# A change to a kernel

A Trainium2 kernel in Tile. Each change is traced through the code before it is run; then its result is given, and at the end why.

## The inputs

From the reference program:

~~~python
D_MODEL = 1024
BATCH = 1
SEQ = 256
DEPTH = 2
DEC_BATCH = 1
DEC_SEQ = 1024
PAST_LEN = 512
GRID_W = 64
N_REC = (DEPTH + 1) // 2
N_ATT = DEPTH // 2
POOL_WIDTH = D_MODEL // 2
POOL_WINDOWS = (2, 4, 8, 16)
POOL_GROUPS = len(POOL_WINDOWS)
POOL_GROUP_DIM = POOL_WIDTH // POOL_GROUPS
REC_WIDTH = D_MODEL // 2
REC_HEAD_DIM = 128
REC_HEADS = REC_WIDTH // REC_HEAD_DIM
CHUNK = 16
REC_IN_WIDTH = 2 * POOL_WIDTH + 5 * REC_WIDTH
REC_OUT_IN = POOL_WIDTH + REC_WIDTH
ATT_HEAD_DIM = 128
ATT_HEADS = D_MODEL // ATT_HEAD_DIM
ATT_KV_HEADS = 2
ATT_WIDTH = ATT_HEADS * ATT_HEAD_DIM
KV_WIDTH = ATT_KV_HEADS * ATT_HEAD_DIM
ATT_IN_WIDTH = 2 * ATT_WIDTH + 2 * KV_WIDTH
AXIS_DIM = ATT_HEAD_DIM // 2
Q_BLOCK = 128
ROPE_THETA = 10000.0
EPS = 1e-6
F_MIN = 1e-6
kernel_name = "hybrid_pool_hgrn2_gqa_prefix_diffusion_step"
_drawn_inputs = setup_inputs
def setup_inputs(seed: int = 0) -> dict:
    key = jax.random.key(seed)
    ks = jax.random.split(key, 21)
    f32 = jnp.float32
    def nrm(k, shape, scale):
        return jax.random.normal(k, shape, f32) * scale
    D = D_MODEL
    return {
        "x_prompt": nrm(ks[0], (BATCH, SEQ, D), 1.0),
        "x_sample": nrm(ks[1], (DEC_BATCH, DEC_SEQ, D), 1.0),
        "c": nrm(ks[2], (DEC_BATCH, D), 1.0),
        "state_hgrn": nrm(ks[3], (DEC_BATCH, N_REC, 2, REC_HEADS, REC_HEAD_DIM, REC_HEAD_DIM), 0.5),
        "cache_k": nrm(ks[4], (DEC_BATCH, N_ATT, PAST_LEN, ATT_KV_HEADS, ATT_HEAD_DIM), 1.0),
        "cache_v": nrm(ks[5], (DEC_BATCH, N_ATT, PAST_LEN, ATT_KV_HEADS, ATT_HEAD_DIM), 1.0),
        "c_ctx": nrm(ks[6], (D,), 1.0),
        "ada_w": nrm(ks[7], (DEPTH, D, 3 * D), 0.5 * D ** -0.5),
        "ada_b": nrm(ks[8], (DEPTH, 3 * D), 0.02),
        "norm_pre": 1.0 + nrm(ks[9], (DEPTH, D), 0.05),
        "norm_post": 1.0 + nrm(ks[10], (DEPTH, D), 0.05),
        "rec_w_in": nrm(ks[11], (N_REC, D, REC_IN_WIDTH), D ** -0.5),
        "rec_lb_logits": nrm(ks[12], (N_REC, 2, REC_WIDTH), 0.1),
        "rec_head_norm": 1.0 + nrm(ks[13], (N_REC, REC_HEAD_DIM), 0.05),
        "pool_w": nrm(ks[14], (N_REC, POOL_GROUPS, POOL_GROUP_DIM, POOL_GROUP_DIM), POOL_GROUP_DIM ** -0.5),
        "pool_scale": 1.0 + nrm(ks[15], (N_REC, POOL_WIDTH), 0.05),
        "rec_w_out": nrm(ks[16], (N_REC, REC_OUT_IN, D), REC_OUT_IN ** -0.5),
        "att_w_in": nrm(ks[17], (N_ATT, D, ATT_IN_WIDTH), D ** -0.5),
        "att_q_norm": 1.0 + nrm(ks[18], (N_ATT, ATT_HEAD_DIM), 0.05),
        "att_k_norm": 1.0 + nrm(ks[19], (N_ATT, ATT_HEAD_DIM), 0.05),
        "att_w_out": nrm(ks[20], (N_ATT, ATT_WIDTH, D), ATT_WIDTH ** -0.5),
    }
def setup_inputs(seed=0):
    import zlib
    import numpy as np
    out = dict(_drawn_inputs(seed))
    spreads = {}
    factors = {'state_hgrn': 8.0,
     'norm_post': 2.858,
     'rec_head_norm': 4.735,
     'pool_scale': 5.469,
     'att_q_norm': 8.0}
    for name, (base, spread) in spreads.items():
        noise = np.random.default_rng([zlib.crc32(name.encode()), seed]).standard_normal(out[name].shape)
        drawn = base * np.exp(spread * noise) if base else spread * noise
        out[name] = __import__('jax').numpy.asarray(drawn.astype(out[name].dtype))
    for name, factor in factors.items():
        out[name] = (out[name] * factor).astype(out[name].dtype)
    return out
~~~

## The kernel

This version passes the check below. Parts that the changes do not touch are left out, as marked.

~~~python
from contextlib import ExitStack
import concourse.bass as bass
import concourse.tile as tile
from concourse import mybir
from concourse._compat import with_exitstack
F32 = mybir.dt.float32
F32R = mybir.dt.float32r
I32 = mybir.dt.int32
U8 = mybir.dt.uint8
AF = mybir.ActivationFunctionType
ALU = mybir.AluOpType
AX = mybir.AxisListType
PSUM = bass.MemoryType.PSUM
DRAM = bass.MemoryType.DRAM
P = 128
D = 1024
KC = D // P
LAT = 1024
CTX = 256
TILES = ((0, 512), (512, 512), (1024, 256))
EPS = 1e-6
F_MIN = 1e-6
WINDOWS = (2, 4, 8, 16)
HEADS = 4
LEVELS = (1, 2, 4, 8, 16, 32, 64)
QHEADS = 8
HD = 128
PAST = 512
SCALE = HD ** -0.5
WPRI = 3000
VSPLIT = 7
VLEFT = 1
XC_STEP = 4
X0_STEP = 7
# ... lines 35 to 41 stand in the diff
G_ORDER = (((0,), range(8)), ((2,), range(4)), ((2, 1), range(4, 8)), ((1,), range(4)))
MID_PB = 5
MID_P0 = 5
MID_A2 = 6
MID_PRI = 300
FPRI2 = 2000
POST_US = 3.2
POST_PC = (5.0, 5.0, 2.0)
FIN_ORDER = (((0,), range(8)), ((1, 2), range(2)), ((1,), range(2, 8)), ((2,), range(2, 8)))
# ... lines 51 to 57 stand in the diff
LOAD_AHEAD = 6
GATE_STEP = 2.6
GATE_US = 8.0
WIN_US = 14.0
SPLIT_AHEAD = 3
RSQRT_SEED = float(0x5F3759DF)
@with_exitstack
def kernel_body(
    ctx: ExitStack,
    tc: tile.TileContext,
    xT, cT, ada, ada_b, npre, npost, w0, lb, hnorm, pool_w, pool_s, w0o,
    w1q, w1g, w1o, qn, kn, ck, cv, st, ident_d, masks_d, rope_c, rope_s, edge_d,
    yT, nst, nk, nv,
):
    nc = tc.nc
    V, A, G, T = nc.vector, nc.scalar, nc.gpsimd, nc.tensor
    dma = nc.sync.dma_start
    cp = ctx.enter_context(tc.tile_pool(name="cp", bufs=1))
    dp = ctx.enter_context(tc.tile_pool(name="dp", bufs=1, space=DRAM))
    def const(name, src, shape):
        t = cp.tile(shape, F32, tag=name, name=name)
        dma(t, src)
        return t
    c_raw = const("c_raw", cT, [P, KC, 2])
    ident = const("ident", ident_d, [P, P])
    adab = const("adab", ada_b, [P, 2, 24])
    pre = const("pre", npre, [P, 2, KC])
    lbt = const("lbt", lb, [P, 8])
    late_consts = []
    def later(name, src, shape):
        t = cp.tile(shape, F32, tag=name, name=name)
        late_consts.append((t, src))
        return t
    post = later("post", npost, [P, 2, KC])
    hn = later("hn", hnorm, [P, 1])
    ps_t = later("ps_t", pool_s, [P, 4])
    inv_d = cp.tile([P, 1], F32, tag="inv_d", name="inv_d")
    V.memset(inv_d, 1.0 / D)
# ... lines 96 to 117 left out
    cat_d = [
        [[dp.tile([P, n], F32, tag=f"cat{l}_{k}_{i}", name=f"cat{l}_{k}_{i}") for i, (_, n) in enumerate(TILES)]
         for k in range(KC)] for l in range(2)
    ]
    x1_d = [[dp.tile([P, n], F32, tag=f"x1_{k}_{i}", name=f"x1_{k}_{i}") for i, (_, n) in enumerate(TILES)] for k in range(KC)]
    g_d = [[dp.tile([P, n], F32, tag=f"g_{k}_{i}", name=f"g_{k}_{i}") for i, (_, n) in enumerate(TILES)] for k in range(KC)]
    q_d = [[dp.tile([P, n], F32, tag=f"q_{k}_{i}", name=f"q_{k}_{i}") for i, (_, n) in enumerate(TILES)] for k in range(KC)]
    small = ctx.enter_context(tc.tile_pool(name="small", bufs=3))
    def rsqrt_cols(src, n, scale):
        v = small.tile([P, 16], F32, tag="rs_v", name="rs_v")[:, :n]
        V.tensor_scalar(v, src, scale, EPS, op0=ALU.mult, op1=ALU.add)
# ... lines 129 to 131 left out
        for _ in range(3):
# ... lines 133 to 213 left out
    def prenorm_apply(l, i, xs, pb, hh, hl, tp, ks=range(KC)):
        n = TILES[i][1]
        s = seq_of(i)
        for k in ks:
            t = tp.tile([P, 512], F32, tag="ht", name="ht")[:, :n]
            V.scalar_tensor_tensor(t, xs[k], a_pre[l][:, k, s : s + 1], pb[:, :n], op0=ALU.mult, op1=ALU.mult)
            A.activation(hh[k], t, AF.Identity, bias=mod[l][:, k, s : s + 1])
            V.scalar_tensor_tensor(hl[k], t, mod[l][:, k, s : s + 1], hh[k].bitcast(F32), op0=ALU.add, op1=ALU.subtract)
    def alloc_h(pool, l, lazy=False):
        def high_slot(i, k, dtype=F32R):
            return pool.tile([P, TILES[i][1]], dtype, tag=f"hh{i}_{k}", name=f"hh{l}_{i}_{k}")
        hh = [[None if lazy else high_slot(i, k) for k in range(KC)] for i in range(len(TILES))]
        hl = [[None] * KC for _ in TILES]
        def low_slot(i, k, dtype):
            return pool.tile([P, TILES[i][1]], dtype, tag=f"hl{i}_{k}", name=f"hl{l}_{i}_{k}")
        return hh, hl, low_slot, high_slot
    wp = ctx.enter_context(tc.tile_pool(name="wp", bufs=1))
    def raw_w(src, name="w_raw"):
        raw = wp.tile([P, 512], F32, tag="wr", name=name, bufs=3)
        dma(raw, src)
# ... lines 234 to 244 left out
    hp0_cm = tc.tile_pool(name="hp0", bufs=1)
    hp0 = hp0_cm.__enter__()
    hh, hl, low0, _ = alloc_h(hp0, 0)
    class Issue:
# ... lines 249 to 256 left out
        def run(self):
            while self.tasks or self.fills:
                best = None
                for t in self.tasks:
                    ok = t[0]() if callable(t[0]) else t[0] <= self.clock
                    if ok and (best is None or t[1] < best[1]):
                        best = t
                if best is not None:
                    r = next(best[2], None)
                    if r is None:
                        self.tasks.remove(best)
                    else:
                        best[0] = r if callable(r) else self.clock + r
                    continue
                r = "end"
                while self.fills and r == "end":
                    r = next(self.fills[0], "end")
                    if r == "end":
                        self.fills.pop(0)
                if r == "end" or r == "blocked":
                    later = [t[0] for t in self.tasks if not callable(t[0]) and t[0] > self.clock]
                    if later:
                        self.clock = min(later)
                    elif self.tasks or self.fills:
                        assert r == "end" and not self.tasks, "no task can go on"
    def mm(out, lhsT, rhs, start, stop):
        T.matmul(out, lhsT, rhs, start=start, stop=stop)
        n = 1
        for x in out.shape[1:]:
            n *= x
        iss.spend(max(n, 256) / 2370.0 if lhsT.dtype == F32R else max(n, 128) / 600.0)
    def transpose(out, src):
        T.transpose(out, src, ident)
        iss.spend(0.11)
    def load_half(w, src, half, pri=WPRI, **kw):
        with tc.high_priority(offset=pri):
            raw = raw_w(src[:, half * 512 : (half + 1) * 512])
            hi, lo = split_w(raw, **kw)
        w[0].extend(hi[:, k * P : (k + 1) * P] for k in range(4))
        w[1].extend(lo[:, k * P : (k + 1) * P] for k in range(4))
    def load_w(src, pri=WPRI, **kw):
        w = [], []
# ... lines 299 to 307 stand in the diff
            mm(ps, w[1][k], rh[k], False, k == KC - 1)
            if k < KC - 1:
                yield 0
        done(ps)
        yield 0
    def chunk_fills(chunks, load, first=None):
        w = first[0] if first else load(chunks[0][0])
        for j, (src, cond, tiles) in enumerate(chunks):
            while not cond():
                yield "blocked"
            nxt = load(chunks[j + 1][0]) if j + 1 < len(chunks) else None
            for make in tiles:
                yield from make(w)
            w = nxt
    iss = Issue()
    ch, cl = [[[None] * KC for _ in TILES] for _ in range(2)]
    def cat_split(i, k, raw, lo_eng):
        n = TILES[i][1]
        ch[i][k] = hp0.tile([P, n], F32R, tag=f"hh{i}_{k}", name=f"ch{i}_{k}")
        cl[i][k] = hp0.tile([P, n], F32R, tag=f"hl{i}_{k}", name=f"cl{i}_{k}")
        A.copy(ch[i][k], raw)
        lo_eng.tensor_tensor(cl[i][k], raw, ch[i][k].bitcast(F32), op=ALU.subtract)
    cat_raw, w_mid = [], []
# ... lines 331 to 339 stand in the diff
        masks = rp.tile([P, 7, P], U8, tag="masks", name="masks")
        ORDER = (1, 0, 2)
        seen = set()
        def has(*keys):
            return lambda: all(k in seen for k in keys)
        def r1(tag, i):
            return rp.tile([P, TILES[i][1]], F32, tag=f"{tag}_{i}", name=f"{tag}_{i}")
        def r2(tag, i):
            return rp.tile([P, 2, TILES[i][1]], F32, tag=f"{tag}_{i}", name=f"{tag}_{i}")
        def silu_evac(ps, out):
            A.activation(out, ps, AF.Sigmoid)
            V.tensor_tensor(out, ps, out, op=ALU.mult)
        def halves(ap, h):
            v = ap.rearrange("p (b two h) -> p b two h", two=2, h=h)
            return v[:, :, 0, :], v[:, :, 1, :]
        def cut(t, off, ln, lev):
            x = t[:, 0, off : off + ln]
            gap = t.ap[1][0]
            return bass.AP(x.tensor, x.offset, [list(x.ap[0]), [2 * lev, ln // (2 * lev)], [lev + gap, 2], [1, lev]])
        Q, F, VT, GT, GP, U, GOT = {}, {}, {}, {}, {}, {}, {}
        def levels(h, i):
            n = TILES[i][1]
            nch = n // P
            yield has(("f", h, 1, i), ("out", h - 1, i)) if h else has(("f", h, 1, i))
            q, f = Q[i], F[i]
            k2 = r2("K2", i)
            for d in range(2):
                G.tensor_scalar(k2[:, d, :], f[:, d, :], -1.0, 1.0, op0=ALU.mult, op1=ALU.add)
            kd = r1("KC", i)
            G.tensor_tensor(kd, k2[:, 0, :], k2[:, 1, :], op=ALU.add)
            q2 = r2("Q2", i)
            V.tensor_tensor(q2[:, 0, :], q, f[:, 1, :], op=ALU.mult)
            V.tensor_tensor(q2[:, 1, :], q, f[:, 0, :], op=ALU.mult)
            am = r1("A", i)
            yield KD_US if h else KD0_US
            pl = lv.tile([P, 512], F32, tag="lv", name="lv_d")[:, :n]
            for c in range(nch):
                s = slice(c * P, (c + 1) * P)
                mm(pl[:, s], kd[:, s], q[:, s], True, True)
            A.copy(am, pl)
            tt, off = f, 0
            def kcopy(lev):
                kc = r1("KC", i)
# ... lines 383 to 389 stand in the diff
                    s = slice(c * P, (c + 1) * P)
                    mm(pl[:, s].rearrange("p (b two h) -> p b two h", two=2, h=lev), kc[:, s],
                       cut(q2, c * P, P, lev), True, True)
                nb = n // (2 * lev)
                gap = tt.ap[1][0]
                x = cut(k2, 0, n, lev)
                t0 = tt[:, 0, 1:2]
                tk = bass.AP(t0.tensor, t0.offset, [list(t0.ap[0]), [2, nb], [gap - 1, 2], [0, lev]])
                V.tensor_tensor(x, x, tk, op=ALU.mult)
                if lev < 64:
                    kc = kcopy(2 * lev)
                shp = [P, nb, lev]
                x = halves(q2[:, 1, :], lev)[1]
                V.tensor_tensor(x, x, halves(tt[:, 0, :], 1)[0].to_broadcast(shp), op=ALU.mult)
                x = halves(q2[:, 0, :], lev)[0]
                V.tensor_tensor(x, x, halves(tt[:, 1, :], 1)[1].to_broadcast(shp), op=ALU.mult)
                if lev == 1:
                    t2 = q.rearrange("p (d b) -> p d b", d=2)
                elif lev < 64:
                    t2 = f[:, :, off : off + nb]
                    off += nb
                else:
                    t2 = small.tile([P, 2, 4], F32, tag="tot", name="tot", bufs=6)[:, :, :nb]
                v = tt.rearrange("p d (b two) -> p d b two", two=2)
                V.tensor_tensor(t2, v[:, :, :, 0], v[:, :, :, 1], op=ALU.mult)
                tt = t2
                am_, pl_ = [t_.rearrange("p (c t) -> p c t", t=P) for t_ in (am, pl)]
                if lev >= 32:
                    for r in range(0, P, lev):
                        c0 = r ^ lev
                        A.copy(am_[r : r + lev, :, c0 : c0 + lev], pl_[r : r + lev, :, c0 : c0 + lev])
                else:
                    V.copy_predicated(am_, masks[:, li, :].unsqueeze(1).to_broadcast([P, nch, P]), pl_)
                if lev < 64:
                    yield LEV_US
            GOT[h, i] = (k2, q2, am, tt)
            seen.add(("got", h, i))
        def vtrans(h, i):
# ... lines 428 to 430 left out
            pt = ms.tile([P, 512], F32, tag="ms", name="vtp")[:, :n]
# ... lines 432 to 434 left out
            seen.add(("v", h, i))
        def s_tile(tag):
            return rp.tile([P, P], F32, tag=tag, name=tag, bufs=6 if tag == "SF" else 9)
        def step(s_prev, a_col, u, tag):
            s_new = s_tile(tag)
            with tc.high_priority(offset=FPRI):
                if s_prev is None:
# ... lines 442 to 445 left out
        def out(h, i, sf, sb):
            n = TILES[i][1]
            nch = n // P
            _, q2, am, _ = GOT[h, i]
            yield has(("g", h, i))
            yield lambda: len([x for x in seen if x[0] == "sq"]) < 2
            v, g = VT[i], GT[i]
            seen.add(("sq", h, i))
            po = ms.tile([P, 512], F32, tag="ms", name="po")[:, :n]
            for c in range(nch):
                s = slice(c * P, (c + 1) * P)
                ops = [(v[:, s], am[:, s])]
                if sf[c] is not None:
                    ops.append((sf[c], q2[:, 1, s]))
                if sb[c] is not None:
# ... lines 461 to 467 left out
            seen.add(("out", h, i))
# ... lines 469 to 472 left out
            seen.discard(("sq", h, i))
# ... lines 474 to 476 left out
            pb = ms.tile([P, 512], F32, tag="ms", name="pb")[:, :n]
# ... lines 478 to 482 left out
            seen.add(("g_used", h, i))
        def finish(h):
            sf = [None] * 10
            sb = [None] * 10
            if h:
                yield has(*[("out", h - 1, i) for i in range(3)])
# ... lines 489 to 492 left out
            def update(i, d):
# ... lines 494 to 496 left out
                pt = ms.tile([P, 512], F32, tag="ms", name="kt_p")[:, :n]
# ... lines 498 to 504 left out
                pu = ms.tile([P, 512], F32, tag="ms", name="u_p")[:, :n]
# ... lines 506 to 521 left out
            yield has(("got", h, 1), ("v", h, 1))
            yield FIN_US
            back(1, (yield from update(1, 1)))
            uf1 = rp.tile([P, 512], F32, tag="UF", name="UF")
            A.copy(uf1, (yield from update(1, 0)))
            yield has(("got", h, 0), ("v", h, 0))
            back(0, (yield from update(0, 1)))
            fwd(0, (yield from update(0, 0)))
            yield 1.0
            iss.spawn(1, out(h, 0, sf[0:4], sb[0:4]))
            yield has(("out", h, 0))
# ... lines 533 to 535 left out
            yield has(("got", h, 2), ("v", h, 2))
            tot = GOT[h, 2][3]
            uf = yield from update(2, 0)
            sf[9] = step(None, None, uf[:, 0:P], "SF")
            fin_f = step(sf[9], tot[:, 0, 1:2], uf[:, P : 2 * P], "SF")
            ub = yield from update(2, 1)
# ... lines 542 to 551 left out
        def pool_tail(g):
            w = WINDOWS[g]
            hw = w // 2
            yield has(*[("u", g, i) for i in range(3)])
            u = U[0]
            E_ = G if g else V
            for i in (0, 1, 2):
                n = TILES[i][1]
                src, st_, tog = u[:, pos[i] - hw : pos[i] + n + hw - 1], 1, 0
                span = n + w - 1
                while st_ < w:
                    span -= st_
                    b = rp.tile([P, 528], F32, tag=f"pb{tog}", name=f"pb{tog}")[:, :span]
                    E_.tensor_tensor(b, src[:, :span], src[:, st_ : st_ + span], op=ALU.add)
                    src, st_, tog = b, st_ * 2, 1 - tog
                if i != 1:
                    E_.tensor_tensor(src[:, 0:hw], src[:, 0:hw], edge[:, g, 0:hw], op=ALU.mult)
                if i != 0 and hw > 1:
                    e = src[:, n - hw + 1 : n]
                    E_.tensor_tensor(e, e, edge[:, g, 8 : 8 + hw - 1], op=ALU.mult)
                if g:
                    yield WIN_US
                d = rp.tile([P, 528], F32, tag=f"pb{tog}", name="pd")[:, :n]
                V.scalar_tensor_tensor(
                    d, src[:, :n], 1.0 / w, u[:, pos[i] : pos[i] + n], op0=ALU.mult, op1=ALU.subtract)
                if i == 2:
                    seen.add(("u_used", g))
                yield PT_US
                yield has(("gp", g, i))
                pp = ms.tile([P, 512], F32, tag="ms", name="pp")[:, :n]
                mm(pp, pw_t[:, g, :], d, True, True)
                V.scalar_tensor_tensor(GP[i], pp, ps_t[:, g : g + 1], GP[i], op0=ALU.mult, op1=ALU.mult)
                dma(cat_d[0][g][i], GP[i])
                if g == 0 and i == 0:
                    dma(cat_raw[0], cat_d[0][0][0])
                    cat_split(0, 0, cat_raw[0], G)
                seen.add(("gp_used", g, i))
        MENG = V
        AENG = {mybir.EngineType.PE}
        def modulations():
            for l, jb in ((0, 4), (0, 5), (1, 2), (1, 0), (1, 3), (1, 1)):
                acc = [rp.tile([P, 512], F32, tag=f"macc{s}", name=f"macc{s}") for s in range(2)]
                for k in range(KC):
                    raw = ada_tile(l, jb, k, rp, "ada", 2)
                    for s in range(2):
                        if k == 0:
                            MENG.tensor_scalar(acc[s], raw, sil_c[:, k, s : s + 1], None, op0=ALU.mult)
                        else:
                            MENG.scalar_tensor_tensor(
                                acc[s], raw, sil_c[:, k, s : s + 1], acc[s], op0=ALU.mult, op1=ALU.add)
                    yield MOD_US
                pm = sm.tile([P, 16], F32, tag="sm", name="pm")[:, :8].rearrange("p (j s) -> p j s", s=2)
                for j in range(4):
                    for s in range(2):
                        mm(pm[:, j, s : s + 1], acc[s][:, j * P : (j + 1) * P], one_c, True, True)
                mod_bias(l, jb, pm)
                yield 0.0
# ... lines 609 to 623 stand in the diff
                    F[i] = r2("F", i)
                f = F[i][:, d, :]
                A.activation(f, ps, AF.Sigmoid)
# ... lines 627 to 641 stand in the diff
                silu_evac(ps, GT[i])
                seen.add(("g", h, i))
            cond = has(*[("g_used", h - 1, i) for i in range(3)]) if h else has()
            return w0[24 + h], cond, [pf(24 + h, i, lambda ps, i=i: done(i, ps)) for i in (0, 1, 2)]
        GROUPS = (3, 2, 1, 0)
        def c_u(g):
            def done(i, ps):
                if i == 0:
                    U[0] = rp.tile([P, UW], F32, tag="pu", name="pu")
                    for lo, hi in ((0, 8), (LOFF + LAT, COFF), (COFF + CTX, UW)):
                        G.memset(U[0][:, lo:hi], 0.0)
                A.copy(U[0][:, pos[i] : pos[i] + TILES[i][1]], ps)
                seen.add(("u", g, i))
            cond = has(("u_used", g + 1)) if g < 3 else has()
            return w0[g], cond, [pf(g, i, lambda ps, i=i: done(i, ps)) for i in (0, 1, 2)]
        def c_gp(g):
            def done(i, ps):
                GP[i] = r1("GP", i)
                silu_evac(ps, GP[i])
                seen.add(("gp", g, i))
                if g == 0 and i == 0:
                    raws = [t[:, j, :] for t in [r2(tag, 0) for tag in ("K2", "Q2", "F")] for j in range(2)]
                    raws += [r1(tag, 0) for tag in ("A", "V")]
                    for k in range(1, KC):
                        dma(raws[k], cat_d[0][k][0])
                        cat_split(0, k, raws[k], G)
                    cat_raw.append(raws[0])
                if g == 0 and i == 1:
                    w_mid.append(load_w(w0o[0], act_hi=True))
            cond = has(*[("gp_used", g + 1, i) for i in range(3)]) if g < 3 else has()
            return w0[4 + g], cond, [pf(4 + g, i, lambda ps, i=i: done(i, ps)) for i in (0, 1, 2)]
        SLOT_TAGS = (
            (("K2", 0), ("Q2", 0), ("F", 0), ("K2", 1)),
            (("Q2", 1), ("A", 0), ("A", 1), ("V", 0), ("V", 1), ("G", 0), ("G", 1)),
            (("Q", 0), ("KC", 0), ("KC", 1), ("pu", 2), ("F", 1), ("UF", 1)),
        )
        def ada_load(jb, half):
            raws = []
            for tag, i in SLOT_TAGS[half]:
                if tag in ("K2", "Q2", "F"):
                    t = r2(tag, i)
                    raws += [t[:, 0, :], t[:, 1, :]]
                elif tag in ("pu", "UF"):
                    t = rp.tile([P, i * 512], F32, tag=tag, name=tag)
                    raws += [t[:, x * 512 : (x + 1) * 512] for x in range(i)]
                else:
                    raws.append(r1(tag, i))
            for k in range(KC):
                dma(raws[k], ada[0, k * P : (k + 1) * P, jb * 512 : (jb + 1) * 512])
            return raws
        X = {}
        def x_of(i, k):
            return X[i, k]
        def x_load(i):
            o, n = TILES[i]
            for k in range(KC):
                X[i, k] = low0(i, k, F32)
                dma(X[i, k], xT[:, k, o : o + n])
        def x_squares(i, acc, eng):
            n = TILES[i][1]
            for k in range(KC):
                if k == 0:
                    A.activation(acc, x_of(i, k), AF.Square)
                else:
                    sq = rp.tile([P, 512], F32, tag="sq", name="sq", bufs=2)[:, :n]
                    A.activation(sq, x_of(i, k), AF.Square)
                    eng.tensor_tensor(acc, acc, sq, op=ALU.add)
        def x_cols(i, acc):
            nch = TILES[i][1] // P
            pc = sm.tile([P, 16], F32, tag="sm", name="pc")[:, :nch]
            for c in range(nch):
                mm(pc[:, c : c + 1], acc[:, c * P : (c + 1) * P], inv_d, True, True)
            return rsqrt_cols(pc, nch, 1.0)
        def x_rows(i, y):
            n = TILES[i][1]
            pb = ms.tile([P, 512], F32, tag="ms", name="pb")[:, :n]
# ... lines 718 to 720 left out
        def x_apply(i, pb, ks):
            n = TILES[i][1]
            s = seq_of(i)
            def low(k, t):
                hl[i][k] = low0(i, k, F32R)
                V.scalar_tensor_tensor(
                    hl[i][k], t, mod[0][:, k, s : s + 1], hh[i][k].bitcast(F32), op0=ALU.add, op1=ALU.subtract)
            held = None
            for k in ks:
                t = rp.tile([P, 512], F32, tag="kt", name="ht", bufs=2)[:, :n]
                V.scalar_tensor_tensor(t, x_of(i, k), a_pre[0][:, k, s : s + 1], pb, op0=ALU.mult, op1=ALU.mult)
                A.activation(hh[i][k], t, AF.Identity, bias=mod[0][:, k, s : s + 1])
                if held:
                    low(*held)
                held = (k, t)
            low(*held)
        def mod_rows(jb, raws, pause, ks=range(KC), sums=None):
            pr = lv.tile([P, 512], F32, tag="lv", name="mod_row")[:2]
            for k in ks:
                mm(pr, sil_c[:, k, :], raws[k], k == ks[0], k == ks[-1])
                yield pause
            row = r1("GP", 0)[:2]
            A.copy(row, pr)
            yield 1.0
            pm = sm.tile([P, 16], F32, tag="sm", name="pm")[:, :8].rearrange("p (j s) -> p j s", s=2)
            for j in range(4):
                c = slice(j * P, (j + 1) * P)
                if sums is None:
                    mm(pm[:, j, :], row[:, c], ident[:2, :2], True, True)
                    continue
                for s in range(2):
                    mm(pm[:, j, s : s + 1], row[:, c], ident[:2, s : s + 1], True, False)
                    mm(pm[:, j, s : s + 1], sums[s][:, c], one_c, False, True)
            mod_bias(0, jb, pm)
        def mod_sums(raws, acc, ks):
            for k in ks:
                for s in range(2):
                    if k == ks[0]:
                        V.tensor_scalar(acc[s], raws[k], sil_c[:, k, s : s + 1], None, op0=ALU.mult)
                    else:
                        V.scalar_tensor_tensor(
                            acc[s], raws[k], sil_c[:, k, s : s + 1], acc[s], op0=ALU.mult, op1=ALU.add)
        def small_loads():
            dma(pw_t, pool_w)
            dma(edge, edge_d)
            for t, src in late_consts:
                dma(t, src)
            for li in range(7):
# ... lines 769 to 775 stand in the diff
            r2_ = ada_load(2, 0)
            x_load(1)
            r0_ = ada_load(0, 1)
            acc = rp.tile([P, 512], F32, tag="macc0", name="xacc")
            x_squares(1, acc, V)
            yield from mod_rows(2, r2_, 0.0)
            mod_pre(0, 0)
            lower_bounds()
            for j in range(3):
                load_part(j, 0)
            r3_ = ada_load(3, 0)
            r1_ = ada_load(1, 2)
            load_part(0, 1)
            load_part(1, 1)
            x_load(0)
            x_load(2)
            rows = mod_rows(0, r0_, 0.0)
            for _ in range(XC_STEP):
                yield next(rows)
            y = x_cols(1, acc)
            yield from rows
            pb = x_rows(1, y)
            x_apply(1, pb, range(4))
            yield from mod_rows(3, r3_, 0.0)
            mod_pre(0, 1)
            seen.add("h1a")
            acc0 = rp.tile([P, 512], F32, tag="macc1", name="xacc")
            x_squares(0, acc0, V)
            acc2 = rp.tile([P, 512], F32, tag="macc0", name="xacc")[:, :CTX]
            x_squares(2, acc2, V)
            small_loads()
            yield 1.0
            rows = mod_rows(1, r1_, 0.5)
            for _ in range(X0_STEP):
                yield next(rows)
            ys = [x_cols(0, acc0), x_cols(2, acc2)]
            yield from rows
            x_apply(1, pb, range(4, 8))
            yield 2.0
            seen.add(("h", 1))
            for i, y in zip((0, 2), ys):
                x_apply(i, x_rows(i, y), range(KC))
                yield 2.0
                seen.add(("h", i))
        first = []
        def opening_fill():
            while "h1a" not in seen:
                yield "blocked"
            gens = [make(w) for make, w, _ in parts]
            for j in range(3):
                for _ in range(4):
# ... lines 827 to 830 left out
            while ("h", 1) not in seen:
                yield "blocked"
            for j in range(3):
                yield from gens[j]
# ... lines 835 to 837 left out
        chunks = [c_v(0, (1,)), c_q(0, rest), c_f(0, 0, rest), c_f(0, 1, rest), c_v(0, rest)]
        for h in range(HEADS):
            g = 3 - h
            if h:
                chunks += [c_q(h), c_f(h, 0), c_f(h, 1), c_v(h)]
            chunks += [c_u(g), c_gp(g), c_g(h)] if h < 3 else [c_g(h), c_u(g), c_gp(g)]
            for j, i in enumerate(ORDER):
# ... lines 845 to 850 left out
        iss.fills.append(chunk_fills(chunks, lambda src: load_w(src, act_hi=True), first))
# ... lines 852 to 855 left out
    hp_cm = tc.tile_pool(name="hp1", bufs=1, side="right", reuse_waits="tile")
# ... lines 857 to 859 left out
    def mid_phase(es):
        ent = es.enter_context
        rp = ent(tc.tile_pool(name="rm", bufs=1, reuse_waits="tile"))
        pj = ent(tc.tile_pool(name="m_pj", bufs=4, space=PSUM, reuse_waits="tile"))
        bc = ent(tc.tile_pool(name="m_bc", bufs=2, space=PSUM, reuse_waits="tile"))
        sm = ent(tc.tile_pool(name="m_sm", bufs=1, space=PSUM, reuse_waits="tile"))
        seen = set()
        def has(*keys):
            return lambda: all(k in seen for k in keys)
# ... lines 869 to 892 left out
        def stats(src, n):
            nch = n // P
            pc = sm.tile([P, 16], F32, tag="sm", name="pc")[:, :nch]
            for c in range(nch):
                mm(pc[:, c : c + 1], src[:, c * P : (c + 1) * P], inv_d, True, True)
# ... lines 898 to 904 left out
        def post_chain(i):
# ... lines 906 to 908 left out
            pb = yield from stats(acc[i], n)
# ... lines 910 to 924 left out
            pb = yield from stats(a2, n)
# ... lines 926 to 935 left out
            seen.add(("h", i))
# ... lines 937 to 942 left out
        def po(o, i):
            return lambda w: proj_fill(pj, f"po_{i}_{o}", i, w, ch[i], cl[i], lambda ps: out_done(o, i, ps))
        def pg(o, i):
            return lambda w: proj_fill(pj, f"pg_{i}_{o}", i, w, hh1[i], hl1[i], lambda ps: g_done(o, i, ps))
# ... lines 947 to 949 left out
        for tiles, os in OUT_ORDER:
            chunks += [(w0o[o], has(), [po(o, i) for i in tiles]) for o in os]
        for tiles, os in G_ORDER:
            cond = has(*[("h", i) for i in tiles])
            chunks += [(w1g[o], cond, [pg(o, i) for i in tiles]) for o in os]
        iss.fills.append(chunk_fills(chunks, lambda src: load_w(src, act_hi=True), w_mid))
# ... lines 956 to 959 left out
    kvp = tc.tile_pool(name="kv", bufs=1, reuse_waits="tile")
# ... lines 961 to 973 left out
    def load_block(col):
        whs, wls = [], []
        for kk in range(KC // 2):
            with tc.high_priority(offset=WPRI):
                raw = raw_w(w1q[col, :, kk * 512 : (kk + 1) * 512])
# ... lines 979 to 982 left out
    def tok_steps(ps, i, c, w, ks=range(KC)):
# ... lines 984 to 996 left out
    def phase_b(es):
        ent = es.enter_context
        rp = ent(tc.tile_pool(name="rb", bufs=2, reuse_waits="tile"))
        pj = ent(tc.tile_pool(name="b_pj", bufs=5, space=PSUM, reuse_waits="tile"))
        tr = ent(tc.tile_pool(name="b_tr", bufs=3, space=PSUM, reuse_waits="tile"))
        seen = set()
        def has(*keys):
            return lambda: all(k in seen for k in keys)
# ... lines 1005 to 1013 left out
        def t256(tag, bufs=2):
# ... lines 1015 to 1084 left out
        def block(b):
            def make(i):
                def gen(w):
                    nch = TILES[i][1] // P
                    zs = []
                    ss = small.tile([P, 8], F32, tag="ss", name="ss")[:, : 2 * nch]
                    new = lambda c: pj.tile([P, 512], F32, tag="pj", name=f"tok_{b}_{i}_{c}")[:, :256]
                    begun = [new(c) for c in range(nch)] if i == 1 else []
                    for ks in (range(4), range(4, 6)) if begun else ():
                        for c in range(nch):
                            yield from tok_steps(begun[c], i, c, w, ks)
                    for c in range(nch):
                        ps = begun[c] if begun else new(c)
                        yield from tok_steps(ps, i, c, w, range(6 if begun else 0, KC))
                        z = t256("zr", 8)
                        A.copy(z, ps)
                        sq = t256("sq", 3)
                        A.activation(sq, ps, AF.Square)
                        V.tensor_reduce(
                            ss[:, 2 * c : 2 * c + 2], sq.rearrange("p (h d) -> p h d", d=HD), axis=AX.X, op=ALU.add)
                        zs.append(z)
                        yield 0
                    iss.spawn(b, normed(b, i, zs, ss))
                return gen
            return b, has(), [make(i) for i in (2, 0, 1)]
        def vgen(i, c):
            def gen(w):
                ps = pj.tile([P, 512], F32, tag="pj", name=f"v_{i}_{c}")[:, :256]
                yield from tok_steps(ps, i, c, w)
# ... lines 1114 to 1118 left out
        chunks = [block(b) for b in range(5)] + [(5, has(), [vgen(i, c) for i, c in vwork[:VSPLIT]])]
# ... lines 1120 to 1125 left out
    def phase_c(es):
        ent = es.enter_context
        rp = ent(tc.tile_pool(name="rc", bufs=2, reuse_waits="tile"))
        ss = ent(tc.tile_pool(name="c_s", bufs=4, space=PSUM, reuse_waits="tile"))
        pt_p = ent(tc.tile_pool(name="c_pt", bufs=2, space=PSUM, reuse_waits="tile"))
        po_p = ent(tc.tile_pool(name="c_po", bufs=2, space=PSUM, reuse_waits="tile"))
# ... lines 1132 to 1157 left out
        def unit_setup(hd, parts):
            rows = parts[-1][4] + 1
            u = dict(hd=hd, parts=parts, rows=rows, sps=[])
# ... lines 1161 to 1163 left out
        def score_part(u, x):
            hd = u["hd"]
            qc, gi, ko, kn_, row = u["parts"][x]
# ... lines 1167 to 1177 left out
        def expo_bias(u):
            u["nm"] = u["mx"]
            if u["rows"] == 1:
                u["nm"] = small.tile([P, 1], F32, tag="nm", name="nm")
                V.tensor_reduce(u["nm"], u["mx"][:, : len(u["parts"])], axis=AX.X, op=ALU.max, negate=True)
        def expo_part(u, x):
            qc, gi, ko, kn_, row = u["parts"][x]
# ... lines 1185 to 1187 left out
        def transpose_part(u, x):
            hd = u["hd"]
            if "pth" not in hd:
                if not late:
                    hp_cm.__exit__(None, None, None)
                    rt_cm = tc.tile_pool(name="rt", bufs=2, side="right", reuse_waits="tile")
# ... lines 1194 to 1201 left out
            qc, gi, ko, kn_, row = u["parts"][x]
# ... lines 1203 to 1221 left out
        def low_part(u):
            if u["lo"] is not None:
                u["lo"]()
                u["lo"] = None
        def totals(hd):
# ... lines 1227 to 1240 left out
            rd = dp.tile([n], F32, tag=f"rd{hd['h']}_{hd['i']}", name=f"rd{hd['h']}_{hd['i']}")
# ... lines 1242 to 1253 left out
        def values(hd):
            n, groups = hd["n"], hd["groups"]
            kcs = [(gi, b) for gi, (_, kn_) in enumerate(groups) for b in range(kn_ // P)]
# ... lines 1257 to 1279 left out
        def v_items(i, c):
            def steps():
                ps = po_p.tile([P, 512], F32, tag="po", name=f"v_{i}_{c}")[:, :256]
                yield from tok_steps(ps, i, c, vw)
# ... lines 1284 to 1292 left out
        for j in range(len(work) + 1):
            cur = None
            if j < len(work):
                i, h, x = work[j]
                for i2, h2, _ in work[j : j + LOAD_AHEAD]:
                    if (i2, h2) not in heads:
                        heads[(i2, h2)] = head_setup(i2, h2)
                for i2, h2, _ in work[j : j + SPLIT_AHEAD]:
# ... lines 1301 to 1303 left out
            nt = len(prev["parts"]) if prev else 0
            ns = len(cur["parts"]) if cur else 0
# ... lines 1306 to 1319 left out
            while gated:
                gate_out(gated.pop())
            if prev:
                hd = prev["hd"]
                if (prev["parts"][-1][0] + 1) * P == hd["n"]:
# ... lines 1325 to 1331 left out
        while gated:
# ... lines 1333 to 1341 left out
    def wide(i):
        quad = lambda tag, dt: late[0].tile([P, 4, 512], dt, tag=tag, name=f"{tag}_{i}")
# ... lines 1344 to 1356 left out
    def fin_phase(es):
        ent = es.enter_context
        rp = ent(tc.tile_pool(name="rf", bufs=1, reuse_waits="tile"))
        pj = ent(tc.tile_pool(name="f_pj", bufs=4, space=PSUM, reuse_waits="tile"))
        bc = ent(tc.tile_pool(name="f_bc", bufs=2, space=PSUM, reuse_waits="tile"))
        sm = ent(tc.tile_pool(name="f_sm", bufs=1, space=PSUM, reuse_waits="tile"))
# ... lines 1363 to 1365 left out
        seen = set()
# ... lines 1367 to 1372 left out
        def later_tiles():
# ... lines 1374 to 1377 left out
            for k in range(KC):
                n = TILES[2][1]
                raw = rp.tile([P, n], F32, tag="craw", name="craw", bufs=3)
                hi, lo = [rp.tile([P, n], F32R, tag=f"{t}2_{k}", name=f"{t}2_{k}") for t in ("ch", "cl")]
# ... lines 1382 to 1386 left out
        def gates():
# ... lines 1388 to 1410 left out
            seen.add("gate")
        def post_chain(i):
# ... lines 1413 to 1422 left out
            yield lambda: "gate" in seen
# ... lines 1424 to 1439 left out
        def done(o, i, ps):
            n = TILES[i][1]
            if i < 2:
                y = quads[i][o // 4][:, o % 4, :]
            else:
                y = y2[o // 2][:, o % 2, :]
            ys[i, o] = y
            with tc.high_priority(offset=FPRI2):
                sq = ring("sq", n, 3) if o else ring("acc", n, 2)
                acc.setdefault(i, sq)
                A.activation(sq, ps, AF.Square)
                A.copy(y, ps)
            if o:
                (V if i == 2 else G).tensor_tensor(acc[i], acc[i], sq, op=ALU.add)
            if o == KC - 1:
                iss.spawn(i, post_chain(i))
        def loader(key):
            if w_first:
                return w_first.pop()
            return load_w(w1o[key[0]], act_hi=True, lo_eng=V if key[1] == (2,) else G)
        def po(o, i):
            return lambda w: proj_fill(pj, f"po_{i}_{o}", i, w, fh[i], fl[i], lambda ps: done(o, i, ps))
# ... lines 1462 to 1469 left out
_INS = ["xT", "cT", "ada", "ada_b", "npre", "npost", "w0", "lb", "hnorm", "pool_w", "pool_s", "w0o",
        "w1q", "w1g", "w1o", "qn", "kn", "ck", "cv", "st", "ident", "masks", "rope_c", "rope_s", "edge"]
_OUTS = [("yT", (P, KC, LAT + CTX)), ("nst", (2, HEADS, P, P)), ("nk", (CTX, 256)), ("nv", (CTX, 256))]
def _constants():
# ... lines 1474 to 1483 left out
    col = (t % 64).astype(np.float32)
    inv = np.float32(10000.0) ** (-np.arange(0, 64, 2, dtype=np.float32) / np.float32(64))
    inv = inv.astype(np.float32)
    ang = np.concatenate([row[:, None] * inv[None, :], col[:, None] * inv[None, :]], axis=-1)
# ... lines 1488 to 1499 left out
def _layout(i):
# ... lines 1501 to 1505 left out
    out = {
# ... lines 1507 to 1512 left out
        "w0": cols(f["rec_w_in"][0]),
# ... lines 1514 to 1529 left out
def kernel(**inputs):
    import numpy as np
    import concourse.bacc as bacc
    from concourse.bass_utils import run_bass_kernel_spmd
# ... lines 1534 to 1536 left out
    for name in _INS:
        a = data[name]
        arrays[f"in_{name}"] = a
        args.append(nc.dram_tensor(f"in_{name}", a.shape, mybir.dt.from_np(a.dtype), kind="ExternalInput").ap())
    for name, shape in _OUTS:
        args.append(nc.dram_tensor(f"out_{name}", shape, F32, kind="ExternalOutput").ap())
# ... lines 1543 to 1552 left out
~~~

## The check

Each version is built for the chip and then run in the instruction-level simulator with its race detector on. The run must end, and the outputs must be finite and agree with the reference within bounds. A version can fail by a data race, a semaphore race, a deadlock, NaN or inf, wrong values, a read of memory that it has not written, or a refusal by the build. The simulator fills memory that was never written with NaN and refuses most reads of bytes that still belong to an earlier tile. Tile gives a tile its slot at its first write; tiles of one tag take their slots in the order in which the code first writes them, while other ready work may be reordered; a deadlock over slots is found when the kernel is built. The race detector takes semaphore waits and drains, with what follows from them, as order. Queue order serves between TensorE's matmuls and transposes, except in the row-tile case below; on another engine it does not order a compute instruction's write after an earlier compute instruction's read, whatever the distance. It also counts as data races, when nothing orders them, two engines on one PSUM bank and 32-partition quadrant, reads included; two matmuls from different row tiles of one tiling mode into one bank and quadrant; and two Pool instructions in which different Q7 cores both read or both write the same 16 partitions, the cores being counted from each operand's start partition. A wait on an engine's compute instruction covers its earlier compute instructions. Most reads of SBUF or PSUM bytes last written under another tensor's name are refused, padding included.

## Change 1, to the kernel above

~~~diff
--- before.py
+++ after.py
@@ -35,7 +35,7 @@
 PT_US = 6.5
 KT_US = 1.2
 PB_US = 4
-FIN_US = 2
+FIN_US = 3.2
 VT_US = 1.5
 PC_US = 2.5
 OUT_ORDER = (((0,), range(8)), ((2, 1), range(4)), ((2,), range(4, 8)), ((1,), range(4, 8)))
@@ -51,7 +51,8 @@
 WXB = 10
 FPRI = 300
 KD0_US = 18
-KD_US = 5
+KD_US = 6.5
+L1_US = 2.4
 ROPE_US = 14
 LEV_US = 7
 MOD_US = 6
@@ -299,9 +300,9 @@
         for half in range(2):
             load_half(w, src, half, pri, **kw)
         return w
-    def proj_fill(pool, name, i, w, rh, rl, done):
+    def proj_fill(pool, name, i, w, rh, rl, done, tag="pj"):
         n = TILES[i][1]
-        ps = pool.tile([P, 512], F32, tag="pj", name=name)[:, :n]
+        ps = pool.tile([P, 512], F32, tag=tag, name=name)[:, :n]
         for k in range(KC):
             mm(ps, w[0][k], rh[k], k == 0, False)
             mm(ps, w[0][k], rl[k], False, False)
@@ -331,9 +332,9 @@
     def phase_a(es):
         ent = es.enter_context
         rp = ent(tc.tile_pool(name="ra", bufs=1, reuse_waits="tile"))
-        pj = ent(tc.tile_pool(name="a_pj", bufs=3, space=PSUM, reuse_waits="tile"))
+        pj = ent(tc.tile_pool(name="a_pj", bufs=2, space=PSUM, reuse_waits="tile"))
         lv = ent(tc.tile_pool(name="a_lv", bufs=2, space=PSUM, reuse_waits="tile"))
-        ms = ent(tc.tile_pool(name="a_ms", bufs=2, space=PSUM, reuse_waits="tile"))
+        ms = ent(tc.tile_pool(name="a_ms", bufs=3, space=PSUM, reuse_waits="tile"))
         sm = ent(tc.tile_pool(name="a_sm", bufs=1, space=PSUM, reuse_waits="tile"))
         pw_t = rp.tile([P, 4, P], F32, tag="pw", name="pw_t")
         edge = rp.tile([P, 4, 16], F32, tag="edge", name="edge")
@@ -383,7 +384,7 @@
                 A.copy(kc.rearrange("p (b two h) -> p b two h", two=2, h=lev), cut(k2, 0, n, lev))
                 return kc
             kc = kcopy(1)
-            yield 1.0
+            yield L1_US
             for li, lev in enumerate(LEVELS):
                 pl = lv.tile([P, 512], F32, tag="lv", name=f"lv_{lev}")[:, :n]
                 for c in range(nch):
@@ -609,15 +610,21 @@
             mod_post(0)
             mod_pre(1, 0)
             mod_pre(1, 1)
-        def pf(oc, i, done):
-            return lambda w: proj_fill(pj, f"pj_{oc}_{i}", i, w, hh[i], hl[i], done)
+        def pf(oc, i, done, key=None, spare=False):
+            def make(w):
+                while key is not None and key not in seen:
+                    yield "blocked"
+                yield from proj_fill(ms if spare else pj, f"pj_{oc}_{i}", i, w, hh[i], hl[i], done, "ms" if spare else "pj")
+            return make
+        def after(kind, h, i):
+            return (kind, h - 1, i) if h else None
         def c_q(h, tiles=ORDER):
             def done(i, ps):
                 Q[i] = r1("Q", i)
                 silu_evac(ps, Q[i])
-            cond = has(*[("got", h - 1, i) for i in range(3)]) if h else has(*[("h", i) for i in tiles])
-            return w0[8 + h], cond, [pf(8 + h, i, lambda ps, i=i: done(i, ps)) for i in tiles]
-        def c_f(h, d, tiles=ORDER):
+            cond = has() if h else has(*[("h", i) for i in tiles])
+            return w0[8 + h], cond, [pf(8 + h, i, lambda ps, i=i: done(i, ps), after("got", h, i)) for i in tiles]
+        def c_f(h, d, tiles=ORDER, spare=False):
             col = d * 4 + h
             def done(i, ps):
                 if d == 0:
@@ -627,15 +634,16 @@
                 A.activation(f, f, AF.Identity, bias=lo_b[:, col : col + 1], scale=one_lo[:, col : col + 1])
                 G.tensor_scalar(f, f, F_MIN, 1.0, op0=ALU.max, op1=ALU.min)
                 seen.add(("f", h, d, i))
-            cond = has(*[("got", h - 1, i) for i in range(3)]) if h else has(*[("h", i) for i in tiles])
-            return w0[12 + col], cond, [pf(12 + col, i, lambda ps, i=i: done(i, ps)) for i in tiles]
+            cond = has() if h else has(*[("h", i) for i in tiles])
+            return w0[12 + col], cond, [
+                pf(12 + col, i, lambda ps, i=i: done(i, ps), after("got", h, i), spare) for i in tiles]
         def c_v(h, tiles=ORDER):
             def done(i, ps):
                 VT[i] = r1("V", i)
                 A.copy(VT[i], ps)
                 iss.spawn(2, vtrans(h, i))
-            cond = has(*[("out", h - 1, i) for i in range(3)]) if h else has(*[("h", i) for i in tiles])
-            return w0[20 + h], cond, [pf(20 + h, i, lambda ps, i=i: done(i, ps)) for i in tiles]
+            cond = has() if h else has(*[("h", i) for i in tiles])
+            return w0[20 + h], cond, [pf(20 + h, i, lambda ps, i=i: done(i, ps), after("out", h, i)) for i in tiles]
         def c_g(h):
             def done(i, ps):
                 GT[i] = r1("G", i)
@@ -769,7 +777,7 @@
                 mf = rp.tile([P, 512], F32, tag="GP_1", name="mf")[:, :P]
                 dma(mf, masks_d[:, li, :])
                 G.tensor_scalar(masks[:, li, :], mf, 1.0, 0.0, op0=ALU.mult, op1=ALU.add)
-        parts = [(make, ([], []), src) for src, _, (make,) in (c_q(0, (1,)), c_f(0, 0, (1,)), c_f(0, 1, (1,)))]
+        parts = [(make, ([], []), src) for src, _, (make,) in (c_q(0, (1,)), c_f(0, 0, (1,)), c_f(0, 1, (1,), True))]
         def load_part(j, half):
             load_half(parts[j][1], parts[j][2], half, 0, act_hi=True)
         def opening():
~~~

### Trace

1. Hunks in order.
- `FIN_US` 2 to 3.2, `KD_US` 5 to 6.5, new `L1_US = 2.4`: delays on the issue clock.
- `proj_fill` gains `tag="pj"`, used for its PSUM tile.
- `a_pj` goes from 3 to 2 bufs, `a_ms` from 2 to 3.
- `levels` yields `L1_US` instead of 1.0 after `kcopy(1)`.
- `pf` becomes a generator `make` with `key` and `spare`; new `after(kind, h, i)`.
- `c_q`, `c_f` and `c_v` drop their all-tile condition for h > 0 and wait per tile on `("got", h-1, i)` or `("out", h-1, i)`.
- The third of `parts` is built with `spare=True`, so its PSUM tile is tag "ms".

2. PSUM space. Each tile is at most `[P, 512]` fp32, 2048 bytes, and takes one bank. Before: 3+2+2+1 = 8. After: 2+2+3+1 = 8. The Trainium skill's PSUM page gives 8 banks, so it fits. Each projection still has a bank to itself, so one group's `start` cannot clear another's bits.

3. Are names and arities right? `pf` passes pool, name, i, w, rh, rl, done and then `"ms" if spare else "pj"`; the eighth parameter is `tag`. `phase_a` calls `ms.tile(..., tag="ms")` with the same shape elsewhere. The unpacking `for src, _, (make,) in (...)` needs a list of one, and `tiles=(1,)` gives one. `c_f(0, 1, (1,), True)` binds `spare`. The `po`/`pg` callers in the other phases keep the default "pj". `key`, `done` and `i` are bound per call of `pf`, so there is no late binding.

4. Do the three opening projections still fit, since they are open at once? `opening_fill` makes `gens` for all three parts and carries each through a first portion before `("h", 1)`. Q and F(d=0) take the two "pj" banks, F(d=1) takes one "ms" bank. With h = 0, `after` is not even consulted differently: it returns None, so `make` yields nothing extra and the four-step stepping meets the same yields as before. A third "pj" tile here would have blocked on two slots; `True` on the third part closes that.

5. Can the "ms" bank held by F(d=1) block the opening? The order of "ms" tiles is: `pb = x_rows(1, y)`, then `seen.add("h1a")`, then the spare tile, then `x_rows(0, ..)`, then `x_rows(2, ..)`. The first `pb` is last read in `x_apply(1, pb, range(4, 8))`, written in the code before `seen.add(("h", 1))` and hence before `x_rows(0)`. So tile 3 takes the third bank and tile 4 the bank of `pb`, even if the spare is still accumulating. A fifth "ms" tile comes at the earliest from `vtrans`, spawned from `c_v(0, (1,))`, a chunk queued behind `opening_fill`, by when the spare's evacuation is written. With 2 "ms" banks this would have been tight; with 3 it closes.

6. The remaining chunks on 2 "pj" banks. `chunk_fills` runs `yield from make(w)` one tile at a time, so at most one "pj" group is open, with its predecessor being evacuated. `make` tests `key` before `proj_fill` creates the tile, so a blocked fill holds no bank.

7. Can a blocked fill stop the tracing at `assert r == "end" and not self.tasks`? For `c_q(1)` tile 1 the key is `("got", 0, 1)`. That needs `levels(0, 1)`, which needs `("f", 0, 1, 1)`, from an earlier fill. A middle trip, `c_v(2)` tile 0: `("out", 1, 0)` needs `("g", 1, 0)`, `("got", 1, ·)` and `("v", 1, ·)`, all from chunks of h = 1 ahead in the list. Last, `c_v(3)` tile 2: `("out", 2, 2)`, likewise from h = 2. No key depends on a fill behind it.

8. Is any single-slot tile replaced while a later instruction still reads the old one? `Q[i]` and `F[i]` are taken once as `q, f` in `levels(h, i)`. The totals at level 64 live in `small` tag "tot", and `GOT` holds only k2, q2, am, tt. After `seen.add(("got", h, i))` neither Q nor F of that tile has a printed reader; q2, k2, "KC" and "A" are separate tags of the same i. The per-tile key therefore covers the tile it replaces. Other tiles have other tags (`f"{tag}_{i}"`).

9. The V tiles. `c_v(h+1)` tile i now rewrites "V_i" after `("out", h, i)` alone. Readers of V_i for head h are `vtrans`, `update(i, d)` and `out(h, i)`. In `finish`, `update(1, 1)`, `update(1, 0)`, `update(0, 1)`, `update(0, 0)` all stand before `iss.spawn(1, out(h, 0, ...))`; `update(2, 0)` and `update(2, 1)` follow with tile 2, whose V is held until `out(h, 2)`. The spawns of out for tiles 1 and 2 are in lines left out, but they need states that those updates feed. `VT[i]` is read in `out` as `v` before the key is set. No early overwrite shows.

10. "tot" has 6 slots, three per head. `levels(h, i)` still waits for `("out", h - 1, i)`, and `finish(h)` for all three outs of h-1, so at most two heads are live. K2, Q2, A writes keep the same guard.

11. Weights. `chunk_fills` loads chunk j+1 at the start of chunk j. With `has()` the load of `c_f(h, 0)` is written before `c_q(h)` blocks, earlier than before. Still only j and j+1 are live, and every matmul on j-1 is already written. The slot counts for split weights are left out, but the number needed is unchanged.

12. Does the shifted timing upset a place guarded by timing only? In `c_gp(0)`, tile 0's `done` takes `r2("K2", 0)`, `r1("V", 0)` and reads `cat_d[0][k][0]` for k up to 7, and k = 7 should come from head 3's out. Its printed condition is only `gp_used` of group 1. If head 3's output for tile 0 were written later in the code, this would read unwritten DRAM. The delays add 1.5 + 1.4 + 1.2 = 4.1 units to head 3's chain, while the fills may come earlier. The fills left after `f(3, 1, 0)` are about 2.6 + 13 + 13 + 13 + 10.4 = 52 units plus the tasks' own matmuls; the chain is 6.5 + 2.4 + 42 plus matmuls and the finish. The margin cannot be formed: the yields of `update` and `out` and lines 845 to 850 are left out. This stays open as a risk, not a finding.

13. Engine legality: no new operand type. The spare bank is read by ScalarE as before; GpSimd's clamp works on SBUF `f`. Bank order between TensorE and ScalarE follows the tracked tile.

14. Weighing. No printed line produces a certain fault. The riskiest new access is F(d=1)'s projection in an "ms" bank during the opening, closed by `ms` having `bufs=3` and by the last read of `pb` standing before `x_rows(0)`. The remaining doubt is the timing-dependent read of `cat_d[0][7][0]` in step 12, which would be an unwritten read. The forecast is that the version passes.

Verdict before the run: it passes the check (chance of passing: 71 in 100).

### Result

The version produced NaN or inf.

~~~text
NonfiniteError: cat0_7_0_111 has 65536 nan elements, 100%
~~~

## Trying a fix

Step 12 left this fault open: `cat0_7_0_111` is `cat_d[0][7][0]`, whose 65536 elements are 128 by 512, all unwritten when `c_gp(0)` traces its tile 0 read. A repair can supply a key from `out(3, 0)`; `("g_used", 3, 0)`, its last line, covers the store.

~~~diff
--- before.py
+++ after.py
@@ -678,5 +678,7 @@
                     w_mid.append(load_w(w0o[0], act_hi=True))
             cond = has(*[("gp_used", g + 1, i) for i in range(3)]) if g < 3 else has()
-            return w0[4 + g], cond, [pf(4 + g, i, lambda ps, i=i: done(i, ps)) for i in (0, 1, 2)]
+            return w0[4 + g], cond, [
+                pf(4 + g, i, lambda ps, i=i: done(i, ps), None if g or i else ("g_used", HEADS - 1, 0))
+                for i in (0, 1, 2)]
         SLOT_TAGS = (
             (("K2", 0), ("Q2", 0), ("F", 0), ("K2", 1)),
~~~

The fill of group 0, tile 0 now waits before it creates its PSUM tile, so the read of `cat_d[0][7][0]` is written after head 3's store. `out(3, 0)` needs only fills ahead in `chunks`, so no cycle shows. The risk is in left-out lines: tasks spawned there, or a second fault that the NaN hid. No buffer count changes, and that risk looks small. Chance of passing: 87 in 100.

The patched version passed the check.

The pass bears out the cause and shows no second fault; the patched version was not run on a chip. That `out(3, 0)` holds the store, before its last line, rests on left-out lines, as does the forecast's claim about the fills it needs. The patch cures the fault and keeps the whole change. It is a little wider than the fault: the projection of tile 0 waits too, though only the loads in `done` need the store. No other printed place to mend shows.

## Why change 1 failed

Tile derives a dependency from accesses in the order in which the code writes them, so a load traced before its store cannot wait for it. Before the change, in the printed code, only pace on the Issue clock put head 3's store first: the fill's `cond` asks only for `gp_used` of group 1. A chip would load whatever HBM held, so wrong data there too, since the program itself has load before store (not run).

The trace in hindsight. Step 12 found the place, the reader, the missing condition and the consequence, then set it aside as "a risk, not a finding" because the margin in clock units could not be formed. With the margin open, nothing printed put the store first. The printed `cond = has(*[("gp_used", g + 1, i) for i in range(3)])` names no event of head 3. The same `done` also takes `r2("K2", 0)` and `r1("V", 0)`, whose tags head 3 also uses. This diff lengthens the delays of head 3's chain and loosens the conditions of the fills, both in the harmful direction.

Step 12's 4.1 is fair as an upper figure for tile 0. Its sum of fills is too large: the load stands in the `done` of tile 0, the first of `(0, 1, 2)`, so the last term is 5.2 and not 10.4, and the sum is about 47, less than the 50.9 of the chain's printed delays (6.5 + 2.4 + 42). Step 7 tested only whether the keys can be met, not whether every reader has one. Step 14 named the unwritten read rightly but ranked the spare "ms" bank as the riskiest access and forecast a pass. The patched version keeps that bank and passes.

To carry over. When a change alters issue delays or loosens fill conditions, list each read of a tile that another task or fill writes, and check that its condition names an event that the code reaches only after the write. A read kept in place only by pace is right only while that pace holds, so after a change of pace it must be shown again and not assumed.
